# A change to a kernel

A Trainium2 kernel in raw Bass. Each change is traced through the code before it is run; then its result is given, and at the end why.

## The inputs

From the reference program:

~~~python
D_MODEL = 1024
BATCH = 1
SEQ = 256
DEPTH = 4
CHUNK = 64
N_MIXERS = 3
EPS = 1e-6
D_FF = 4 * D_MODEL
MEM_LEN = 256
X_HEADS = 4
X_HEAD_DIM = 256
X_WIDTH = X_HEADS * X_HEAD_DIM
SSM_D_INNER = 2 * D_MODEL
SSM_HEAD_DIM = 64
SSM_HEADS = SSM_D_INNER // SSM_HEAD_DIM
SSM_GROUPS = 8
SSM_HPG = SSM_HEADS // SSM_GROUPS
SSM_STATE = 128
SSM_CONV = 4
SSM_BC = SSM_GROUPS * SSM_STATE
SSM_CONV_DIM = SSM_D_INNER + 2 * SSM_BC
SSM_IN = SSM_D_INNER + SSM_CONV_DIM + SSM_HEADS + X_WIDTH
DIFF_HEADS = 8
DIFF_HEAD_DIM = 64
DIFF_V_DIM = 2 * DIFF_HEAD_DIM
DIFF_QK = DIFF_HEADS * 2 * DIFF_HEAD_DIM
DIFF_WIDTH = DIFF_HEADS * DIFF_V_DIM
DIFF_IN = 2 * DIFF_QK + DIFF_WIDTH + X_WIDTH
Q_BLOCK = 128
SGU_BLOCK = 128
SGU_GROUPS = 8
SGU_WIDTH = D_MODEL
SGU_GROUP_DIM = SGU_WIDTH // SGU_GROUPS
SGU_IN = 2 * SGU_WIDTH + X_WIDTH
N_SSM = (DEPTH + 2) // 3
N_DIFF = (DEPTH + 1) // 3
N_SGU = DEPTH // 3
kernel_name = 'hybrid_streaming_encoder_trunk'
~~~

The reference program's inputs, by name, type and shape:

~~~text
x: float32 [1, 256, 1024]
mem: float32 [1, 256, 1024]
norm_mix: float32 [4, 1024]
norm_ffn: float32 [4, 1024]
mem_norm: float32 [1024]
w_mem_kv: float32 [4, 1024, 2048]
xq_norm: float32 [4, 256]
xk_norm: float32 [4, 256]
w_ff1: float32 [4, 1024, 4096]
w_ff2: float32 [4, 4096, 1024]
w_in_ssm: float32 [2, 1024, 7200]
ssm_conv_w: float32 [2, 4, 4096]
ssm_conv_b: float32 [2, 4096]
ssm_dt_bias: float32 [2, 32]
ssm_a_log: float32 [2, 32]
ssm_d: float32 [2, 32]
ssm_gate_norm: float32 [2, 2048]
w_out_ssm: float32 [2, 3072, 1024]
w_in_diff: float32 [1, 1024, 4096]
diff_q_norm: float32 [1, 64]
diff_k_norm: float32 [1, 64]
diff_lq1: float32 [1, 64]
diff_lk1: float32 [1, 64]
diff_lq2: float32 [1, 64]
diff_lk2: float32 [1, 64]
diff_sub_norm: float32 [1, 128]
w_out_diff: float32 [1, 2048, 1024]
w_in_sgu: float32 [1, 1024, 3072]
sgu_v_norm: float32 [1, 1024]
sgu_w_s: float32 [1, 8, 128, 128]
sgu_b_s: float32 [1, 8, 128]
w_out_sgu: float32 [1, 2048, 1024]
~~~

## The kernel

This version passes the check below. Parts that the changes do not touch are left out, as marked.

~~~python
import math
from contextlib import ExitStack
import numpy as np
import concourse.bass as bass
from concourse import mybir
F32 = mybir.dt.float32
F32R = mybir.dt.float32r
I32 = mybir.dt.int32
ALU = mybir.AluOpType
ACT = mybir.ActivationFunctionType
AX = mybir.AxisListType
P = 128
D, SEQ, DEPTH, DFF = 1024, 256, 4, 4096
MEM = 256
TT = SEQ // P
XH, XD = 4, 256
DIN, SH, SG, SHD, SN, TAPS = 2048, 32, 8, 64, 128, 4
HPG = SH // SG
GW = DIN // SG
BC = SG * SN
XBC = DIN + 2 * BC
DH, DHD = 8, 64
SGG, SGW = 8, 128
EPS = 1e-6
COLS = 512
UK = 2
UNIT = UK * COLS
RING = 4
AHEAD = 4
KIND = [i % 3 for i in range(DEPTH)]
SSM, DIFF, SGU = 0, 1, 2
MIXT = {SSM: DIN // P, DIFF: D // P, SGU: D // P}
CROSS0 = 16
LAMBDA_INIT = 0.8 - 0.6 * math.exp(-0.3 * 1)
RSQRT_SEED = float(0x5F3759DF)
PC = {}
# ... lines 37 to 41 left out
NPC = _n
RW = {"dt_bias": 0, "a_log": 64, "ssm_d": 128, "lq1": 192, "lk1": 256, "lq2": 320, "lk2": 384}
NRW = 448
CN = {"ident": 0, "upto": 128, "after": 256, "dist": 384, "sgu_mask": 384 + 384}
NCN = CN["sgu_mask"] + 128
COST = {
# ... lines 48 to 55 left out
LATE = 2.0
class Job:
    def __init__(self, plan, banks, act, dve):
        self.banks, self.readers = banks, (act, dve)
        self.done = self.act = self.dve = 0
        self.before = []
        for b in banks:
            old = plan.last.get(b)
            if old is not None and old not in self.before:
                assert old.is_read(), (b, len(plan.steps))
                self.before.append(old)
            plan.last[b] = self
    def is_read(self):
        return self.done and (self.act or not self.readers[0]) and (self.dve or not self.readers[1])
    def finish(self, plan):
        plan.n_jobs += 1
        self.done = plan.n_jobs
    def read_act(self, plan):
        if self.readers[0]:
            plan.n_act += 1
            self.act = plan.n_act
    def read_dve(self, plan):
        if self.readers[1]:
            plan.n_dve += 1
            self.dve = plan.n_dve
class Plan:
    def __init__(self):
        self.steps, self.units, self.release = [], [], []
        self.n_jobs = self.n_act = self.n_dve = self.n_used = 0
        self.last, self.pair, self.misc = {}, 1, (4, 5, 6, 7)
        self.misc_at = 0
        self.threads, self.parts, self.n = [], {}, {}
        self.shared = False
        self.low_later = self.ticks = 0
        self.load, self.lo_on, self.lo_n, self.n_lo = [0.0, 0.0], [], [], [0, 0]
        self.build()
    def count(self, what):
        self.n[what] = self.n.get(what, 0) + 1
        return self.n[what]
    def step(self, kind, **kw):
        kw["kind"] = kind
        kw.setdefault("w", len(self.units))
        kw["low_later"] = self.low_later
        self.steps.append(kw)
        self.n[kind, "placed"] = self.n.get((kind, "placed"), 0) + 1
        a, d, p = COST.get(kind, (0, 0, 0))
        self.work(a, d, p)
        return kw
    def in_order(self, kind, n):
        while self.n.get((kind, "placed"), 0) < n:
            yield 1
    def work(self, act, dve, pe):
        for e, c in enumerate((act, dve)):
            self.load[e] = max(self.load[e] + c - pe, 0.0)
    def stream_job(self, act, dve):
        self.pair ^= 1
        banks = (2 * self.pair, 2 * self.pair + 1)
        self.until(lambda: all(b not in self.last or self.last[b].is_read() for b in banks))
        return Job(self, banks, act, dve)
    def misc_job(self, act, dve, read=True):
        for _ in range(len(self.misc)):
            self.misc_at += 1
            bank = self.misc[self.misc_at % len(self.misc)]
            if bank not in self.last or self.last[bank].is_read():
                break
        job = Job(self, (bank,), act, dve)
        job.finish(self)
        if read:
            job.read_act(self)
            job.read_dve(self)
        return job
    def spawn(self, thread, delay=0):
        entry = [delay, thread, len(self.units), None]
        self.threads.append(entry)
        if delay == 0:
            self.advance(entry)
        return entry
    def is_late(self, kind):
        if kind is None:
            return False
        return any(c and self.load[e] > LATE for e, c in enumerate(COST[kind][:2]))
    def advance(self, entry, early=False):
        while entry[0] <= 0 and (early or not self.is_late(entry[3])):
            try:
                said = next(entry[1])
            except StopIteration:
                self.threads.remove(entry)
                return
            entry[0], entry[3] = said if isinstance(said, tuple) else (said, None)
    def turned(self, *keys):
        return all(k in self.ready and (len(self.units) > self.ready_at[k][0] or self.ticks > self.ready_at[k][1]) for k in keys)
    def tick(self, early=False):
        self.ticks += 1
        for entry in list(self.threads):
            if early or entry[2] < len(self.units):
                entry[0] -= 1
                self.advance(entry, early)
    def until(self, there):
        for _ in range(100):
            if there():
                return
            self.tick(early=True)
        assert False
    def low_part_on(self, u):
        return 1
    def unit(self, form, src, weight, job, first, last, part, at=None, nf=0, then=None):
        u = len(self.units)
        self.units.append(weight)
# ... lines 164 to 178 left out
        self.tick()
    def block(self, form, src, weight, col, job, then):
        for n in range(4):
            self.unit(form, src, (weight, n * UK, col), job, n == 0, n == 3, self.parts[src][n], ((2 * n, 2 * n + 1),) * 2,
                      then=then if n == 3 else None)
    def evac(self, job, evac, **kw):
        job.read_act(self)
        job.read_dve(self)
        return self.step("evac", job=job, evac=evac, **kw)
    def turn(self, src, m, dst, hi, lo, gain, ready):
        job = self.misc_job(True, True)
        self.step("turn", src=src, m=m, dst=dst, hi=hi, lo=lo, gain=gain, ready=ready, job=job)
        return job
    def sum_squares(self, src, nb, x_dve=0):
        self.step("ssq", src=src, nb=nb, n=self.count("ssq"), x_dve=x_dve, rms=self.n.get("rms", 0), rms_ffn=self.n.get("rms_ffn", 0))
    def rms(self, what):
        n = self.count("rms")
        self.step("rms", what=what, n=n, ssq=self.n["ssq"])
        return n
    def rms_ffn(self):
        n = self.count("rms_ffn")
        self.step("rms_ffn", n=n, ssq=self.n["ssq"])
    def row_norm(self, job, groups, r, dst, tile, gain):
# ... lines 202 to 223 left out
        self.turning = self.spawn(rest())
    def normed(self, src, weight, col, groups, r, dst, n, gain):
        job = self.stream_job(True, True)
        self.block("nat", src, weight, col, job, lambda: self.row_norm(job, groups, r, dst, 4 * n, gain))
    def plain(self, form, src, weight, col, evac, **kw):
        job = self.stream_job(True, False)
        self.block(form, src, weight, col, job, lambda: self.evac(job, evac, **kw))
        return job
    def key(self, i, n):
        self.normed("mem", ("w_mem_kv", i), n * COLS, 2, ("m", self.r_m), "kT", n, ("xk", i))
    def value(self, i, n):
        if not self.units:
            job = self.v_act[n] = self.stream_job(True, False)
            def later():
                yield 2
                self.evac(job, "v", nb=n, r=("m", self.r_m))
            self.block("nat", "mem", ("w_mem_kv", i), (2 + n) * COLS, job, lambda: self.spawn(later()))
            return
        self.v_act[n] = self.plain("nat", "mem", ("w_mem_kv", i), (2 + n) * COLS, "v", nb=n, r=("m", self.r_m))
    def query(self, i, weight, col, n, r):
        self.normed("hT", weight, col + n * COLS, 2, r, "qT", n, ("xq", i))
# ... lines 245 to 250 left out
        job = self.misc_job(True, True, read=False)
# ... lines 252 to 267 left out
        job = self.misc_job(True, True)
        self.step("x_out", n=n, h=h, pT=pT.act, v=self.v_act[h // 2].act, job=job)
        self.parts["cross", h] = job
    def cross(self, i, spacing):
        for h in range(XH):
            while not self.turned(("kT", h // 2), ("qT", h // 2)):
                yield 1
            self.spawn(self.head(i, h))
            yield spacing
# ... lines 277 to 314 left out
    def x_norm(self, i):
        self.misc = (4, 5, 6, 7)
        for nb in range(2):
            self.sum_squares("x", nb, self.x_halves[nb])
        r = self.rms("x")
        n = self.count("xn")
        yield 2
        self.step("xn", n=n, rms=r)
        yield 2
        yield from self.x_turns(i, n)
    def x_turns(self, i, n):
        for m in range(4):
            self.parts["hT"].append(self.turn("xn", m, "hT", (2 * m, 2 * m + 1), (2 * m, 2 * m + 1), ("norm_mix", 8 * i + 2 * m), ("xn_new", n)))
            if m % 2:
                yield 1
    def accumulators(self):
        a = Job(self, (2 * self.pair ^ 2, (2 * self.pair ^ 2) + 1), False, True)
        b = Job(self, (2 * self.pair, 2 * self.pair + 1), False, True)
        return a, b
# ... lines 334 to 336 left out
        def added(job, nb):
            job.read_dve(self)
            self.step("x_add", job=job, nb=nb, r=r)
        def first_turns():
            if what == "turn":
                self.parts["hT"] = []
                for m in range(2):
                    self.parts["hT"].append(self.turn("x", m, "hT", (2 * m, 2 * m + 1), (2 * m, 2 * m + 1), (gain[0], gain[1] + 2 * m),
                                                      ("dve_free", a.dve)))
# ... lines 346 to 379 left out
        def unit(n, job, nb, last, then):
            key, tile, at = order[n]
            self.until(lambda: key in self.parts)
            self.unit("nat", "act", (name, tile, nb * COLS), job, n == 0, last, self.parts[key], at, then=then)
# ... lines 384 to 397 left out
        def relu2(job, b):
            nf = self.count("ff")
            job.read_act(self)
            job.read_dve(self)
            self.step("relu2", job=job, nf=nf, b=b)
            def rest():
                yield 1
                self.step("ff_split", nf=nf, b=b)
            self.spawn(rest())
        def up(b):
            job = Job(self, up_banks[b > 0], True, True)
            self.block("wide", "hT", ("w_ff1", i), b * COLS, job, lambda: relu2(job, b))
        def unit(b, k, job, nb, last, then):
            t0 = (4 * b + k) % 24
            self.unit("nat", "act", (("w_ff2", i), 4 * b + k, nb * COLS), job, b == 0 and k == 0, last, None, ((t0, t0 + 1),) * 2,
                      nf=i * nblk + b + 1, then=then)
        def down(b):
            if b == 0:
                acc.extend((Job(self, a_banks, False, True), Job(self, (6, 7), False, True)))
            for k in (0, 2):
                for nb in range(2):
                    unit(b, k, acc[nb], nb, False, None)
# ... lines 420 to 445 left out
        job = self.misc_job(False, True, read=False)
        job.done = 0
# ... lines 448 to 464 left out
        def conv_block(ft):
            job = self.stream_job(True, True)
            def taps():
                if 0 < ft < 16:
                    self.until(lambda: ft // 4 - 1 in xs_act)
                self.step("conv", l=l, ft=ft, half=0, job=job, n=self.count("conv"))
                self.spawn(silu(job, ft))
            self.block("feat", "hT", w, DIN + ft * P, job, taps)
        def masked(g, done):
            while self.decay_act is None:
                yield 1
            self.step("ssd_mv", g=g, l=l, n=l * SG + g, done=done)
            ready["mv", g] = True
        def weighted(g):
            while g // 2 not in xs_act or ("mv", g) not in ready or (g and ("xd", g - 1) not in ready):
                yield 1
            self.step("ssd_xd", g=g, l=l, n=l * SG + g, xs=xs_act[g // 2])
            ready["xd", g] = True
# ... lines 483 to 511 left out
        def square(g):
            n = l * SG + g
            self.step("yg_square", g=g, n=n)
            if g in (3, 5, 7):
                self.spawn(group_norm({3: (0, 1, 2, 3), 5: (4, 5), 7: (6, 7)}[g]), 1)
            yield 1
        def group_norm(gs):
            n = self.count("gn")
            self.step("group_r", what=SSM, n=n, first=gs[0] * TT, count=len(gs) * TT, squares=("yg_sq", l * SG + gs[-1] + 1))
            yield 2, "group_scale"
            for g in gs:
                k = self.count("mix")
                self.step("group_scale", g=g, gn=n)
                yield 1, "turn"
                self.parts["mix", g] = self.turn("mix", g, "act", (g, 8 + g), (g, 8 + g), ("gate", 16 * l + 2 * g), ("mix_new", k))
# ... lines 527 to 550 left out
    def dt_chain(self, i, l, job):
        job.read_dve(self)
        self.step("dt", job=job)
        yield 1
        tj = self.misc_job(False, True)
        self.step("dt_turn", l=l, n=l + 1, dtT=job.dve, job=tj)
        yield 1
        self.step("dt_soft", l=l, n=l + 1, expa=self.n["expa"])
        yield 8
        job = self.misc_job(True, False)
        self.step("decay", n=l + 1, job=job)
        self.decay_act = job.act
# ... lines 563 to 566 left out
        def lam():
            self.step("lam", n=self.count("expa"))
            yield 0
# ... lines 570 to 593 left out
        def heads():
            for h in range(DH):
                while not self.turned(("dq", h // 4), ("dk", h // 4)) or h // 4 not in dv_act:
                    yield 1
                self.spawn(one(h))
                yield 4
        def o_norm(half):
            n = self.count("gn")
            self.step("group_r", what=DIFF, n=n, first=8 * half, count=8, squares=("act_free", o_act[4 * half + 3]))
            yield 2, "o_scale"
            k = self.count("mix")
            self.step("o_scale", half=half, gn=n)
            for m in range(2 * half, 2 * half + 2):
                yield 1, "turn"
                self.parts["mix", m] = self.turn("mix", m, "act", (2 * m, 2 * m + 1), (8 + 2 * m, 9 + 2 * m), ("dsub", 0), ("mix_new", k))
# ... lines 609 to 631 left out
        def load():
            self.step("sgu_load", nf=self.n["ff"])
            yield 2
            self.step("sgu_mask")
        self.spawn(load(), 2)
        u_act = {}
        def squares(job, nb):
            yield 1
            self.step("sgu_red", nb=nb, n=nb + 1)
            if nb == 1:
                yield 1
                n = self.count("gn")
                self.step("group_r", what=SGU, n=n, first=0, count=16, squares=("sg_red", 2))
                yield 1
                for t in range(TT):
                    for nb in range(2):
                        yield 1, "sgu_scale"
                        self.step("sgu_scale", t=t, nb=nb, gn=n, last=t == 1 and nb == 1)
        def mixing():
            for half in range(2):
                jobs = []
                for t in range(TT):
                    jobs.append(self.misc_job(False, True))
                    self.step("sgu_mix", t=t, half=half, u_act=u_act[half], job=jobs[-1])
                    yield 1
                for m in range(2 * half, 2 * half + 2):
                    at = (2 * m, 2 * m + 1)
                    self.parts["mix", m] = self.turn("mix", m, "act", at, at, None, ("dve_free", jobs[-1].dve))
                    yield 1
# ... lines 661 to 677 left out
def bass_trunk(nc, A, out):
    plan = Plan()
    steps, NU = plan.steps, len(plan.units)
    ctx = ExitStack()
    with ctx:
        at = [-(-nc.sbuf_base // 64) * 64]
        def sb(name, shape, dt=F32, offset=None):
            size = -(-int(np.prod(shape[1:])) * (2 if dt == mybir.dt.bfloat16 else 4) // 32) * 32
            if offset is None:
                offset = at[0]
                at[0] += size
            return nc.alloc_sbuf_tensor_at(name, shape, dt, offset=offset)
        def here():
            return at[0]
# ... lines 692 to 702 left out
        raw = sb("raw", [P, RING, UNIT])
        w_hi_t = sb("w_hi_t", [P, RING, UNIT], F32R)
        w_lo_t = sb("w_lo_t", [P, RING, UNIT], F32R)
        mix = sb("mix", [P, TT, DIN])
        qT = sb("qT", [P, 8, SEQ])
        consts = sb("consts_sb", [P, NCN])
# ... lines 709 to 735 left out
        E = sb("E", [P, TT, HPG * P], F32, o_s2 + 4096)
# ... lines 737 to 746 left out
        def stat(n):
            cur[0] += n
            assert cur[0] <= 272
            return st[:, cur[0] - n:cur[0]]
# ... lines 751 to 764 left out
        ps = ctx.enter_context(nc.psum_tensor("ps", [P, 8, 512], F32))
        def sem(name):
            return ctx.enter_context(nc.semaphore(name))
        raw_in = [sem(f"raw_in{s}") for s in range(RING)]
        w_hi, w_used = sem("w_hi"), sem("w_used")
        w_lo = [sem("w_lo_pool"), sem("w_lo_dve")]
        job_done, act_free, dve_free = sem("job_done"), sem("act_free"), sem("dve_free")
        ident_in, gain_in, pc_in, consts_in, rows_in, x_in, stored = [sem(n) for n in ("ident_in", "gain_in", "pc_in", "consts_in", "rows_in", "x_in", "stored")]
        mem_in = [sem(f"mem_in{m}") for m in range(4)]
        zeros_in, w_half = sem("zeros_in"), sem("w_half")
        tail_done, tail_added = sem("tail_done"), sem("tail_added")
        act_chain, dve_chain = sem("act_chain"), sem("dve_chain")
        setup_done, expa_done = sem("setup_done"), sem("expa_done")
        sumsq, r_new, r_ffn_new, xn_new = sem("sumsq"), sem("r_new"), sem("r_ffn_new"), sem("xn_new")
        red_new, rn_new, pool_chain = sem("red_new"), sem("rn_new"), sem("pool_chain")
        conv_in, conv_out = sem("conv_in"), sem("conv_out")
        dt_abs, dt_exp, dt_den, adt_new = sem("dt_abs"), sem("dt_exp"), sem("dt_den"), sem("adt_new")
        mv_new, m_new, xdt_new, xw_new, yg_new, yg_sq = [sem(n) for n in ("mv_new", "m_new", "xdt_new", "xw_new", "yg_new", "yg_sq")]
        gr_new, mix_new, x_pn = sem("gr_new"), sem("mix_new"), sem("x_pn")
        d_nb, d_p, d_a = sem("d_nb"), sem("d_p"), sem("d_a")
        ff_r, ff_hi, ff_lo = sem("ff_r"), sem("ff_hi"), sem("ff_lo")
        sg_in, sg_w, sg_sq, sg_red, sg_v = sem("sg_in"), sem("sg_w"), sem("sg_sq"), sem("sg_red"), sem("sg_v")
        ready_sems = {"mem_in0": mem_in[0], "mem_in1": mem_in[1], "mem_in2": mem_in[2], "mem_in3": mem_in[3], "xn_new": xn_new, "mix_new": mix_new, "dve_free": dve_free}
        ident = consts[:, CN["ident"]:CN["ident"] + P]
        upto = consts[:, CN["upto"]:CN["upto"] + P]
        after = consts[:, CN["after"]:CN["after"] + P]
        dist = consts[:, CN["dist"]:CN["dist"] + 384]
        sgu_mask = consts[:, CN["sgu_mask"]:CN["sgu_mask"] + P]
        def col(name, k=0):
            return pc[:, PC[name] + k:PC[name] + k + 1]
        def src_view(name):
            return {"mem": mix[:, :, D:2 * D], "xn": mix[:, :, 0:D], "x": x[:, :, :], "mix": mix[:, :, :]}[name]
        mem_cols = slice(PC["mem_norm"], PC["mem_norm"] + 8)
        T = {"memT": memT, "hT": hT, "act": actT}
        R = {"m": r_m, "x": r_x}
        def gains(step):
            g = step["gain"]
            if g is None:
                return None
            if g[0] == "dsub":
                return [gsub, gsub]
            return [col(g[0], g[1]), col(g[0], g[1] + 1)]
        def turn_gains(step):
            name, i = step["gain"]
            if name == "dq":
                return [gq8, gq8]
            if name == "dk":
                return [col("dk"), col("dk")]
            if name == "xq":
                return [gx16[:, 2 * i:2 * i + 1], gx16[:, 2 * i + 1:2 * i + 2]]
            return [col("xk", 2 * i), col("xk", 2 * i + 1)]
        block = ctx.enter_context(nc.Block())
        @block.sync
        def _(sp):
            half = D // 2
            m_in = A["mem"].rearrange("a (t p) d -> p (a t) d", p=P)
            x_rows = A["x"].rearrange("a (t p) d -> p (a t) d", p=P)
            def mem_part(m):
                c = slice(m * 2 * P, (m + 1) * 2 * P)
                sp.dma_start(mix[:, :, D + c.start:D + c.stop], m_in[:, :, c]).then_inc(mem_in[m], 16)
            def weights(u):
                sp.dma_start(raw[:, u % RING, :], A["wstream"][u]).then_inc(raw_in[u % RING], 16)
            g = mem_cols
            for m in range(3):
                mem_part(m)
                weights(m)
            mem_part(3)
            weights(3)
            sp.dma_start(x[:, :, :], x_rows).then_inc(x_in, 16)
            sp.dma_start(pc[:, 0:g.start], A["percol"][:, 0:g.start]).then_inc(pc_in, 16)
            sp.dma_start(pc[:, g.stop:NPC], A["percol"][:, g.stop:NPC]).then_inc(pc_in, 16)
            sp.dma_start(rw[:, :], A["rows"].partition_broadcast(P)).then_inc(rows_in, 16)
            sp.dma_start(consts[:, P:], A["consts"][:, P:]).then_inc(consts_in, 16)
            for u in range(RING, NU):
                sp.wait_ge(w_lo[plan.lo_on[u - RING]], plan.lo_n[u - RING])
                weights(u)
            x_out = out.rearrange("a (t p) d -> p (a t) d", p=P)
            sp.wait_ge(dve_free, plan.x_halves[0])
            sp.dma_start(x_out[:, :, 0:half], x[:, :, 0:half]).then_inc(stored, 16)
            for t in range(TT):
                sp.wait_ge(tail_added, t + 1)
                sp.dma_start(x_out[:, t, half:D], x[:, t, half:D]).then_inc(stored, 16)
            sp.wait_ge(stored, 48)
        @block.gpsimd
        def _(pool):
            links = [0]
            low = [0]
            def link(ins):
                links[0] += 1
                ins.then_inc(pool_chain, 1)
                pool.wait_ge(pool_chain, links[0])
# ... lines 856 to 870 left out
            def over(a, groups, width):
                return a.unsqueeze(2).to_broadcast([P, groups, width])
            def heads(a, n=HPG):
                return a.rearrange("p (h c) -> p h c", h=n)
            def lo_to(n):
                while low[0] < min(n, NU):
                    u = low[0]
                    if plan.lo_on[u] == 0:
                        pool.wait_ge(w_hi, u + 1)
                        for h in range(2):
                            c = slice(h * COLS, (h + 1) * COLS)
                            ins = pool.tensor_tensor(w_lo_t[:, u % RING, c], raw[:, u % RING, c], w_hi_t[:, u % RING, c].bitcast(F32), ALU.subtract)
                        ins.then_inc(w_lo[0], 1)
                    low[0] += 1
            for s in steps:
                k = s["kind"]
                lo_to(s["w"] + AHEAD if k == "mm" else s["w"] + AHEAD - 1)
                if k == "rms":
                    pool.wait_ge(sumsq, s["ssq"])
                    parts = (ss_mem if s["what"] == "mem" else ss_x).rearrange("p (t n) -> p t n", t=TT)
                    link(pool.tensor_tensor(ss, parts[:, :, 0], parts[:, :, 1], ALU.add))
                    y, y2 = {"mem": (r_m, r_m2), "x": (r_x, r_x2)}[s["what"]]
                    rsqrt(y, ss, D).then_inc(r_new, 1)
                    pool.wait_ge(r_new, s["n"])
# ... lines 895 to 959 left out
        def _(pe):
            def banks_free(job):
                for b in job.before:
                    if b.act:
                        pe.wait_ge(act_free, b.act)
                    if b.dve:
                        pe.wait_ge(dve_free, b.dve)
            def split(job):
                pe.wait_ge(act_free, job.act)
                pe.wait_ge(dve_free, job.dve)
            def keep_busy(n):
                for _ in range(n):
                    pe.matmul(ps[:, 7, 0:P], nt[:, 0, 0:P], nt[:, 0, 0:P], start=True, stop=True)
            pe.wait_ge(zeros_in, 1)
            keep_busy(7)
            pe.wait_ge(ident_in, 16)
            for s in steps:
                k = s["kind"]
                if k == "mm":
                    job, u, first, last = s["job"], s["u"], s["first"], s["last"]
                    hi, lo = T[{"mem": "memT", "hT": "hT", "act": "act"}[s["src"]]]
                    if first:
                        banks_free(job)
                    if s["part"]:
                        split(s["part"])
                    if s["nf"]:
                        pe.wait_ge(ff_hi, s["nf"])
                        pe.wait_ge(ff_lo, s["nf"])
                    pe.wait_ge(w_hi, u + 1)
                    pe.wait_ge(w_lo[plan.lo_on[u]], plan.lo_n[u])
                    wh, wl = w_hi_t[:, u % RING, :], w_lo_t[:, u % RING, :]
                    if s["form"] == "nat":
                        for t in range(TT):
                            o = ps[:, job.banks[t], :]
                            tok = slice(t * P, (t + 1) * P)
                            for c in range(UK):
                                ah, al = hi[:, s["at"][0][c], tok], lo[:, s["at"][1][c], tok]
                                n = slice(c * COLS, (c + 1) * COLS)
                                pe.matmul(o, ah, wh[:, n], start=first and c == 0, stop=False)
                                pe.matmul(o, ah, wl[:, n], start=False, stop=False)
                                mm = pe.matmul(o, al, wh[:, n], start=False, stop=last and c == UK - 1)
# ... lines 1001 to 1026 left out
                    else:
                        o = ps[:, job.banks[0], 0:SEQ]
                        for kt in range(8):
                            n = slice(kt * P, (kt + 1) * P)
                            pe.matmul(o, wh[:, n], hi[:, kt, :], start=kt == 0, stop=False)
                            pe.matmul(o, wh[:, n], lo[:, kt, :], start=False, stop=False)
                            mm = pe.matmul(o, wl[:, n], hi[:, kt, :], start=False, stop=kt == 7)
                    mm.then_inc(w_used if plan.release[u][0] == "used" else job_done, 1)
                elif k == "turn":
                    banks_free(s["job"])
                    pe.wait_ge(ready_sems[s["ready"][0]], s["ready"][1])
                    src, m, b = src_view(s["src"]), s["m"], s["job"].banks[0]
                    for f in range(2):
                        for t in range(TT):
                            mm = pe.transpose(ps[:, b, f * SEQ + t * P:f * SEQ + (t + 1) * P], src[:, t, (2 * m + f) * P:(2 * m + f + 1) * P], ident)
                    mm.then_inc(job_done, 1)
                    if s["src"] == "mem" and m < 2:
                        keep_busy(7 - m)
                elif k == "nt_turn":
                    banks_free(s["job"])
                    pe.wait_ge(dve_free, s["nt"])
                    m, b = s["m"], s["job"].banks[0]
                    for f in range(2):
                        for t in range(TT):
                            mm = pe.transpose(ps[:, b, f * SEQ + t * P:f * SEQ + (t + 1) * P], nt[:, t, (2 * m + f) * P:(2 * m + f + 1) * P], ident)
                    mm.then_inc(job_done, 1)
                elif k == "dt_turn":
# ... lines 1054 to 1072 left out
                elif k == "ssd_a":
                    g, n = s["g"], s["n"]
                    jobs = s["jobs"]
                    def decays(b):
                        job = jobs["S", b]
                        banks_free(job)
                        o = ps[:, job.banks[0], :]
                        pe.matmul(o, after_r[:, :], mv_hi[:, b, :], start=True, stop=False)
                        pe.matmul(o, after_r[:, :], mv_lo[b][:, :], start=False, stop=True).then_inc(job_done, 1)
# ... lines 1082 to 1089 left out
                    banks_free(jobs["B"])
                    pe.transpose(ps[:, jobs["B"].banks[0], 0:P], bcT[:, g, 0:P], ident).then_inc(job_done, 1)
                    decays(1)
                elif k == "ssd_b":
# ... lines 1094 to 1121 left out
                elif k == "d_turn":
# ... lines 1123 to 1127 left out
                    pe.transpose(ps[:, b, P:2 * P], a[:, P:2 * P], ident)
                    pe.transpose(ps[:, b, 2 * P:3 * P], a[:, 2 * P:3 * P], ident).then_inc(job_done, 1)
                elif k == "d_av":
                    h, job = s["h"], s["job"]
# ... lines 1132 to 1178 left out
        def _(act):
            links = [0]
            cast = [0]
            def link(ins):
                links[0] += 1
                ins.then_inc(act_chain, 1)
                act.wait_ge(act_chain, links[0])
            def cast_to(n):
                while cast[0] < min(n, NU):
                    u = cast[0]
                    act.wait_ge(raw_in[u % RING], 16 * (u // RING + 1))
                    if u >= RING:
                        kind, value = plan.release[u - RING]
                        act.wait_ge(w_used if kind == "used" else job_done, value)
                        act.wait_ge(w_lo[plan.lo_on[u - RING]], plan.lo_n[u - RING])
                    if u == 0:
                        act.activation(w_hi_t[:, 0, 0:COLS], raw[:, 0, 0:COLS], ACT.Copy).then_inc(w_half, 1)
                        act.activation(w_hi_t[:, 0, COLS:UNIT], raw[:, 0, COLS:UNIT], ACT.Copy).then_inc(w_hi, 1)
                    else:
                        act.activation(w_hi_t[:, u % RING, :], raw[:, u % RING, :], ACT.Copy).then_inc(w_hi, 1)
                    cast[0] += 1
            def scale_of(s):
                if not s["r"]:
                    return lambda t: 1.0
                act.wait_ge(r_new, s["r"][1])
                return lambda t: R[s["r"][0]][:, t:t + 1]
            act.dma_start(consts[:, 0:P], A["consts"][:, 0:P]).then_inc(ident_in, 16)
            act.dma_start(pc[:, mem_cols], A["percol"][:, mem_cols]).then_inc(gain_in, 16)
            act.wait_ge(ident_in, 16)
            act.activation(junk[:, 0:P], ident, ACT.Copy).then_inc(act_chain, 1)
            links[0] += 1
            act.wait_ge(act_chain, links[0])
            act.wait_ge(gain_in, 16)
            for s in steps:
                k = s["kind"]
                cast_to(s["w"] + AHEAD if k == "mm" else s["w"] + AHEAD - 1)
                if k == "setup":
                    act.wait_ge(pc_in, 32)
                elif k == "sgu_load":
                    act.wait_ge(ff_lo, s["nf"])
                    act.dma_start(wsT[:, :, :], A["sgu_wT"]).then_inc(sg_in, 16)
                    act.dma_start(sgain[:, :], A["sgu_gain"].partition_broadcast(P)).then_inc(sg_in, 16)
# ... lines 1221 to 1226 left out
                elif k == "ssq":
# ... lines 1228 to 1239 left out
                    for t in range(TT):
                        ins = act.activation(xdt[:, s["nb"], :, :].rearrange("p t c -> p (t c)"), src_view(s["src"])[:, t, c], ACT.Square, accum_out=sums[:, 2 * t + s["nb"]:2 * t + s["nb"] + 1])
                        if t == 0:
                            link(ins)
                    ins.then_inc(sumsq, 1)
                    act.wait_ge(sumsq, s["n"])
                elif k == "turn":
                    job, hi, g = s["job"], T[s["dst"]][0], gains(s)
                    b = job.banks[0]
                    act.wait_ge(job_done, job.done)
                    for f in range(2):
                        ins = act.activation(hi[:, s["hi"][f], :], ps[:, b, f * SEQ:(f + 1) * SEQ], ACT.Copy, scale=g[f] if g else 1.0)
                    ins.then_inc(act_free, 1)
                elif k == "nt_turn":
                    dst = {"kT": kT, "qT": qT, "dq": dqT, "dk": dkT}[s["dst"]]
                    act.wait_ge(job_done, s["job"].done)
                    if s["dst"] == "qT":
                        i = s["gain"][1]
                        for f in range(2):
                            ins = act.activation(dst[:, s["tile"] + f, :], ps[:, s["job"].banks[0], f * SEQ:(f + 1) * SEQ], ACT.Copy,
                                                 scale=gx16[:, 2 * i + f:2 * i + f + 1])
                    else:
                        ins = act.activation(dst[:, s["tile"]:s["tile"] + 2, :].rearrange("p a b -> p (a b)"), ps[:, s["job"].banks[0], :], ACT.Copy,
# ... lines 1263 to 1299 left out
                elif k == "dt_turn":
                    act.wait_ge(dt_abs, s["n"])
                    act.activation(dts[1], dts[0], ACT.Exp, scale=-1.0).then_inc(dt_exp, 1)
                elif k == "decay":
                    act.wait_ge(job_done, s["job"].done)
                    act.activation(decay[:, :], ps[:, s["job"].banks[0], 0:2 * SH], ACT.Exp).then_inc(act_free, 1)
                elif k == "xs_turn":
                    for t, job in enumerate(s["jobs"]):
                        act.wait_ge(job_done, job.done)
                        act.activation(xs[:, t, s["k"] * COLS:(s["k"] + 1) * COLS], ps[:, job.banks[0], :], ACT.Copy).then_inc(act_free, 1)
                elif k == "ssd_a":
                    jobs = s["jobs"]
                    act.wait_ge(job_done, jobs["S", 0].done)
                    act.activation(E[:, 0, :], ps[:, jobs["S", 0].banks[0], :], ACT.Exp).then_inc(act_free, 1)
                    act.wait_ge(job_done, jobs["B"].done)
                    act.activation(Bn[:, :], ps[:, jobs["B"].banks[0], 0:P], ACT.Copy).then_inc(act_free, 1)
                    act.wait_ge(job_done, jobs["S", 1].done)
                    act.activation(E[:, 1, :], ps[:, jobs["S", 1].banks[0], :], ACT.Exp).then_inc(act_free, 1)
                elif k == "ssd_b":
                    job = s["jobs"]["H"]
                    act.wait_ge(job_done, job.done)
                    act.activation(hst[:, :], ps[:, job.banks[0], 0:GW], ACT.Copy).then_inc(act_free, 1)
                elif k == "yg_square":
                    act.wait_ge(yg_new, s["n"] + 1)
# ... lines 1324 to 1345 left out
                elif k == "d_turn":
                    act.wait_ge(job_done, s["job"].done)
                    act.activation(daT[:, :], ps[:, s["job"].banks[0], 0:384], ACT.Copy).then_inc(act_free, 1)
                elif k == "d_av":
                    h, job = s["h"], s["job"]
# ... lines 1351 to 1375 left out
                elif k == "x_turn":
                    act.wait_ge(job_done, s["job"].done)
                    act.activation(xpT[:, s["n"] % 2, :], ps[:, s["job"].banks[0], :], ACT.Copy).then_inc(act_free, 1)
                elif k == "x_out":
                    act.wait_ge(job_done, s["job"].done)
                    t0 = CROSS0 + 2 * s["h"]
                    act.activation(act_hi[:, t0:t0 + 2, :].rearrange("p a b -> p (a b)"), ps[:, s["job"].banks[0], :], ACT.Copy).then_inc(act_free, 1)
                elif k == "relu2":
                    job, r = s["job"], rf[s["nf"] % 2]
# ... lines 1385 to 1392 left out
                elif k == "ff_split":
                    act.wait_ge(ff_r, s["nf"])
                    t0 = 4 * s["b"] % 24
                    act.activation(act_hi[:, t0:t0 + 4, :].rearrange("p a b -> p (a b)"), rf[s["nf"] % 2][:, :], ACT.Copy).then_inc(ff_hi, 1)
            cast_to(NU)
        @block.vector
        def _(dve):
            links = [0]
            def link(ins):
                links[0] += 1
                ins.then_inc(dve_chain, 1)
                dve.wait_ge(dve_chain, links[0])
            def over(a, groups, width):
                return a.unsqueeze(2).to_broadcast([P, groups, width])
            def heads(a, n=HPG):
                return a.rearrange("p (h c) -> p h c", h=n)
            low = [0]
            def lo_to(n):
                while low[0] < min(n, NU):
                    u = low[0]
                    if u == 0:
                        for h, (s, n) in enumerate(((w_half, 1), (w_hi, 1))):
                            c = slice(h * COLS, (h + 1) * COLS)
                            dve.wait_ge(s, n)
                            ins = dve.tensor_tensor(w_lo_t[:, 0, c], raw[:, 0, c], w_hi_t[:, 0, c].bitcast(F32), ALU.subtract)
                        ins.then_inc(w_lo[1], 1)
                    elif plan.lo_on[u] == 1:
                        dve.wait_ge(w_hi, u + 1)
                        dve.tensor_tensor(w_lo_t[:, u % RING, :], raw[:, u % RING, :], w_hi_t[:, u % RING, :].bitcast(F32), ALU.subtract)\
                            .then_inc(w_lo[1], 1)
                    low[0] += 1
            dve.memset(nt[:, 0, 0:P], 0.0).then_inc(zeros_in, 1)
            dve.wait_ge(gain_in, 16)
            for s in steps:
                k = s["kind"]
                lo_to(s["w"] + AHEAD - (k != "mm") - s["low_later"])
                if k == "setup":
                    dve.wait_ge(pc_in, 32)
                    link(dve.scalar_tensor_tensor(out=gq8, in0=col("dq"), scalar=DHD ** -0.5, in1=col("dk"), op0=ALU.mult, op1=ALU.mult))
                    link(dve.scalar_tensor_tensor(out=gx16[:, :], in0=pc[:, PC["xq"]:PC["xq"] + 8], scalar=XD ** -0.5,
                                                  in1=pc[:, PC["xk"]:PC["xk"] + 8], op0=ALU.mult, op1=ALU.mult))
                    link(dve.tensor_scalar(gsub, col("dsub"), 1.0 - LAMBDA_INIT, None, ALU.mult))
# ... lines 1435 to 1448 left out
                    dve.reciprocal(r_ff, ss_f).then_inc(r_ffn_new, 1)
                elif k == "xn":
                    dve.wait_ge(r_new, s["rms"])
                    for t in range(TT):
                        ins = dve.tensor_scalar(mix[:, t, 0:D], x[:, t, :], r_x[:, t:t + 1], None, ALU.mult)
                    ins.then_inc(xn_new, 1)
                elif k == "turn":
                    job, (hi, lo), g = s["job"], T[s["dst"]], gains(s)
                    b = job.banks[0]
                    dve.wait_ge(act_free, job.act)
                    for f in range(2):
                        a, h = lo[:, s["lo"][f], :], hi[:, s["hi"][f], :].bitcast(F32)
                        if g is None:
                            ins = dve.tensor_tensor(a, ps[:, b, f * SEQ:(f + 1) * SEQ], h, ALU.subtract)
                        else:
                            ins = dve.scalar_tensor_tensor(out=a, in0=ps[:, b, f * SEQ:(f + 1) * SEQ], scalar=g[f], in1=h, op0=ALU.mult, op1=ALU.subtract)
                    ins.then_inc(dve_free, 1)
                elif k == "norm_red":
                    job, ng = s["job"], s["groups"]
                    dve.wait_ge(act_free, job.act)
                    dve.tensor_reduce(ssn[:, 0:TT * ng], nt[:, :, :].rearrange("p t (g c) -> p (t g) c", g=ng), AX.X, ALU.add).then_inc(red_new, 1)
                elif k == "norm_mul":
                    job, ng = s["job"], s["groups"]
                    dve.wait_ge(act_free, job.act)
                    dve.wait_ge(rn_new, s["n"])
                    if s["r"]:
# ... lines 1475 to 1501 left out
                    dve.tensor_copy(dtT[0:SH, :], ps[0:SH, s["job"].banks[0], 0:SEQ]).then_inc(dve_free, 1)
# ... lines 1503 to 1507 left out
                    dve.tensor_tensor(heads(acc, TT), heads(ps[:, s["job"].banks[0], 0:2 * SH], TT), bias, ALU.add).then_inc(dve_free, 1)
# ... lines 1509 to 1621 left out
                    dve.tensor_reduce(xnb[:, q:q + 2], ps[:, s["job"].banks[0], :].rearrange("p (t m) -> p t m", t=TT), AX.X, ALU.max,
                                      negate=True).then_inc(dve_free, 1)
# ... lines 1624 to 1634 left out
                elif k == "x_out":
                    dve.wait_ge(act_free, s["job"].act)
                    t0 = CROSS0 + 2 * s["h"]
                    dve.tensor_tensor(act_lo[:, t0:t0 + 2, :].rearrange("p a b -> p (a b)"), ps[:, s["job"].banks[0], :],
                                      act_hi[:, t0:t0 + 2, :].rearrange("p a b -> p (a b)").bitcast(F32), ALU.subtract).then_inc(dve_free, 1)
                elif k == "relu2":
                    job, r = s["job"], rf[s["nf"] % 2]
# ... lines 1642 to 1650 left out
                elif k == "ff_split":
                    dve.wait_ge(ff_hi, s["nf"])
                    t0 = 4 * s["b"] % 24
                    dve.tensor_tensor(act_lo[:, t0:t0 + 4, :].rearrange("p a b -> p (a b)"), rf[s["nf"] % 2][:, :],
                                      act_hi[:, t0:t0 + 4, :].rearrange("p a b -> p (a b)").bitcast(F32), ALU.subtract).then_inc(ff_lo, 1)
                elif k == "x_add":
                    job = s["job"]
# ... lines 1658 to 1677 left out
def columns(a):
    return np.ascontiguousarray(a.reshape(-1, P).T)
# ... lines 1680 to 1685 left out
    at = CN["dist"]
# ... lines 1687 to 1692 left out
def kernel(**inputs):
# ... lines 1694 to 1715 left out
    aps = {k[3:]: nc.dram_tensor(k, v.shape, F32, kind="ExternalInput").ap() for k, v in arrays.items()}
    out = nc.dram_tensor("out_0", a["x"].shape, F32, kind="ExternalOutput").ap()
# ... lines 1718 to 1721 left out
~~~

## The check

Each version is built for the chip and then run in the instruction-level simulator with its race detector on. The run must end, and the outputs must be finite and agree with the reference within bounds. A version can fail by a data race, a semaphore race, a deadlock, NaN or inf, wrong values, a read of memory that it has not written, or a refusal by the build. The simulator fills memory that was never written with NaN and refuses most reads of bytes that still belong to an earlier tile.

## Change 1, to the kernel above

~~~diff
--- before.py
+++ after.py
@@ -771,7 +771,8 @@
         job_done, act_free, dve_free = sem("job_done"), sem("act_free"), sem("dve_free")
         ident_in, gain_in, pc_in, consts_in, rows_in, x_in, stored = [sem(n) for n in ("ident_in", "gain_in", "pc_in", "consts_in", "rows_in", "x_in", "stored")]
         mem_in = [sem(f"mem_in{m}") for m in range(4)]
-        zeros_in, w_half = sem("zeros_in"), sem("w_half")
+        zeros_in, w0_in, w_half, w0_lo = sem("zeros_in"), sem("w0_in"), sem("w_half"), sem("w0_lo")
+        t0_hi, t0_lo = sem("t0_hi"), sem("t0_lo")
         tail_done, tail_added = sem("tail_done"), sem("tail_added")
         act_chain, dve_chain = sem("act_chain"), sem("dve_chain")
         setup_done, expa_done = sem("setup_done"), sem("expa_done")
@@ -825,17 +826,23 @@
             def weights(u):
                 sp.dma_start(raw[:, u % RING, :], A["wstream"][u]).then_inc(raw_in[u % RING], 16)
             g = mem_cols
-            for m in range(3):
-                mem_part(m)
-                weights(m)
+            mem_part(0)
+            sp.dma_start(raw[:, 0, 0:COLS], A["wstream"][0][:, 0:COLS]).then_inc(w0_in, 16)
+            mem_part(1)
+            sp.dma_start(raw[:, 0, COLS:UNIT], A["wstream"][0][:, COLS:UNIT]).then_inc(raw_in[0], 16)
+            weights(1)
+            mem_part(2)
+            weights(2)
             mem_part(3)
             weights(3)
             sp.dma_start(x[:, :, :], x_rows).then_inc(x_in, 16)
+            sp.wait_ge(w_lo[plan.lo_on[0]], plan.lo_n[0])
+            weights(RING)
             sp.dma_start(pc[:, 0:g.start], A["percol"][:, 0:g.start]).then_inc(pc_in, 16)
             sp.dma_start(pc[:, g.stop:NPC], A["percol"][:, g.stop:NPC]).then_inc(pc_in, 16)
             sp.dma_start(rw[:, :], A["rows"].partition_broadcast(P)).then_inc(rows_in, 16)
             sp.dma_start(consts[:, P:], A["consts"][:, P:]).then_inc(consts_in, 16)
-            for u in range(RING, NU):
+            for u in range(RING + 1, NU):
                 sp.wait_ge(w_lo[plan.lo_on[u - RING]], plan.lo_n[u - RING])
                 weights(u)
             x_out = out.rearrange("a (t p) d -> p (a t) d", p=P)
@@ -882,6 +889,9 @@
                             ins = pool.tensor_tensor(w_lo_t[:, u % RING, c], raw[:, u % RING, c], w_hi_t[:, u % RING, c].bitcast(F32), ALU.subtract)
                         ins.then_inc(w_lo[0], 1)
                     low[0] += 1
+            link(pool.memset(ident, 1.0))
+            pool.affine_select(out=ident, in_=ident, pattern=[[-1, P]], compare_op=ALU.is_equal, fill=0.0, base=0, channel_multiplier=1)\
+                .then_inc(ident_in, 1)
             for s in steps:
                 k = s["kind"]
                 lo_to(s["w"] + AHEAD if k == "mm" else s["w"] + AHEAD - 1)
@@ -972,7 +982,7 @@
                     pe.matmul(ps[:, 7, 0:P], nt[:, 0, 0:P], nt[:, 0, 0:P], start=True, stop=True)
             pe.wait_ge(zeros_in, 1)
             keep_busy(7)
-            pe.wait_ge(ident_in, 16)
+            pe.wait_ge(ident_in, 1)
             for s in steps:
                 k = s["kind"]
                 if k == "mm":
@@ -980,11 +990,30 @@
                     hi, lo = T[{"mem": "memT", "hT": "hT", "act": "act"}[s["src"]]]
                     if first:
                         banks_free(job)
-                    if s["part"]:
+                    if s["part"] and u:
                         split(s["part"])
                     if s["nf"]:
                         pe.wait_ge(ff_hi, s["nf"])
                         pe.wait_ge(ff_lo, s["nf"])
+                    if u == 0:
+                        pe.wait_ge(w_half, 1)
+                        pe.wait_ge(w0_lo, 1)
+                        for c in range(UK):
+                            if c == 0:
+                                pe.wait_ge(t0_hi, 1)
+                                pe.wait_ge(t0_lo, 1)
+                            else:
+                                split(s["part"])
+                                pe.wait_ge(w_hi, 1)
+                                pe.wait_ge(w_lo[1], 1)
+                            for t in range(TT):
+                                o, tok, n = ps[:, job.banks[t], :], slice(t * P, (t + 1) * P), slice(c * COLS, (c + 1) * COLS)
+                                ah, al = hi[:, s["at"][0][c], tok], lo[:, s["at"][1][c], tok]
+                                pe.matmul(o, ah, w_hi_t[:, 0, n], start=c == 0, stop=False)
+                                pe.matmul(o, ah, w_lo_t[:, 0, n], start=False, stop=False)
+                                mm = pe.matmul(o, al, w_hi_t[:, 0, n], start=False, stop=False)
+                        mm.then_inc(w_used, 1)
+                        continue
                     pe.wait_ge(w_hi, u + 1)
                     pe.wait_ge(w_lo[plan.lo_on[u]], plan.lo_n[u])
                     wh, wl = w_hi_t[:, u % RING, :], w_lo_t[:, u % RING, :]
@@ -1038,7 +1067,8 @@
                     src, m, b = src_view(s["src"]), s["m"], s["job"].banks[0]
                     for f in range(2):
                         for t in range(TT):
-                            mm = pe.transpose(ps[:, b, f * SEQ + t * P:f * SEQ + (t + 1) * P], src[:, t, (2 * m + f) * P:(2 * m + f + 1) * P], ident)
+                            bf = 4 if s["src"] == "mem" and m == 0 and f else b
+                            mm = pe.transpose(ps[:, bf, f * SEQ + t * P:f * SEQ + (t + 1) * P], src[:, t, (2 * m + f) * P:(2 * m + f + 1) * P], ident)
                     mm.then_inc(job_done, 1)
                     if s["src"] == "mem" and m < 2:
                         keep_busy(7 - m)
@@ -1192,7 +1222,6 @@
                         act.wait_ge(w_used if kind == "used" else job_done, value)
                         act.wait_ge(w_lo[plan.lo_on[u - RING]], plan.lo_n[u - RING])
                     if u == 0:
-                        act.activation(w_hi_t[:, 0, 0:COLS], raw[:, 0, 0:COLS], ACT.Copy).then_inc(w_half, 1)
                         act.activation(w_hi_t[:, 0, COLS:UNIT], raw[:, 0, COLS:UNIT], ACT.Copy).then_inc(w_hi, 1)
                     else:
                         act.activation(w_hi_t[:, u % RING, :], raw[:, u % RING, :], ACT.Copy).then_inc(w_hi, 1)
@@ -1202,12 +1231,13 @@
                     return lambda t: 1.0
                 act.wait_ge(r_new, s["r"][1])
                 return lambda t: R[s["r"][0]][:, t:t + 1]
-            act.dma_start(consts[:, 0:P], A["consts"][:, 0:P]).then_inc(ident_in, 16)
             act.dma_start(pc[:, mem_cols], A["percol"][:, mem_cols]).then_inc(gain_in, 16)
-            act.wait_ge(ident_in, 16)
+            act.wait_ge(ident_in, 1)
             act.activation(junk[:, 0:P], ident, ACT.Copy).then_inc(act_chain, 1)
             links[0] += 1
             act.wait_ge(act_chain, links[0])
+            act.wait_ge(w0_in, 16)
+            act.activation(w_hi_t[:, 0, 0:COLS], raw[:, 0, 0:COLS], ACT.Copy).then_inc(w_half, 1)
             act.wait_ge(gain_in, 16)
             for s in steps:
                 k = s["kind"]
@@ -1247,8 +1277,11 @@
                     job, hi, g = s["job"], T[s["dst"]][0], gains(s)
                     b = job.banks[0]
                     act.wait_ge(job_done, job.done)
+                    first = s["src"] == "mem" and s["m"] == 0
                     for f in range(2):
-                        ins = act.activation(hi[:, s["hi"][f], :], ps[:, b, f * SEQ:(f + 1) * SEQ], ACT.Copy, scale=g[f] if g else 1.0)
+                        ins = act.activation(hi[:, s["hi"][f], :], ps[:, 4 if first and f else b, f * SEQ:(f + 1) * SEQ], ACT.Copy, scale=g[f] if g else 1.0)
+                        if first and f == 0:
+                            ins.then_inc(t0_hi, 1)
                     ins.then_inc(act_free, 1)
                 elif k == "nt_turn":
                     dst = {"kT": kT, "qT": qT, "dq": dqT, "dk": dkT}[s["dst"]]
@@ -1411,17 +1444,16 @@
                 while low[0] < min(n, NU):
                     u = low[0]
                     if u == 0:
-                        for h, (s, n) in enumerate(((w_half, 1), (w_hi, 1))):
-                            c = slice(h * COLS, (h + 1) * COLS)
-                            dve.wait_ge(s, n)
-                            ins = dve.tensor_tensor(w_lo_t[:, 0, c], raw[:, 0, c], w_hi_t[:, 0, c].bitcast(F32), ALU.subtract)
-                        ins.then_inc(w_lo[1], 1)
+                        dve.wait_ge(w_hi, 1)
+                        dve.tensor_tensor(w_lo_t[:, 0, COLS:UNIT], raw[:, 0, COLS:UNIT], w_hi_t[:, 0, COLS:UNIT].bitcast(F32), ALU.subtract).then_inc(w_lo[1], 1)
                     elif plan.lo_on[u] == 1:
                         dve.wait_ge(w_hi, u + 1)
                         dve.tensor_tensor(w_lo_t[:, u % RING, :], raw[:, u % RING, :], w_hi_t[:, u % RING, :].bitcast(F32), ALU.subtract)\
                             .then_inc(w_lo[1], 1)
                     low[0] += 1
             dve.memset(nt[:, 0, 0:P], 0.0).then_inc(zeros_in, 1)
+            dve.wait_ge(w_half, 1)
+            dve.tensor_tensor(w_lo_t[:, 0, 0:COLS], raw[:, 0, 0:COLS], w_hi_t[:, 0, 0:COLS].bitcast(F32), ALU.subtract).then_inc(w0_lo, 1)
             dve.wait_ge(gain_in, 16)
             for s in steps:
                 k = s["kind"]
@@ -1455,13 +1487,19 @@
                 elif k == "turn":
                     job, (hi, lo), g = s["job"], T[s["dst"]], gains(s)
                     b = job.banks[0]
-                    dve.wait_ge(act_free, job.act)
+                    first = s["src"] == "mem" and s["m"] == 0
+                    if not first:
+                        dve.wait_ge(act_free, job.act)
                     for f in range(2):
+                        if first:
+                            dve.wait_ge(*((act_free, job.act) if f else (t0_hi, 1)))
                         a, h = lo[:, s["lo"][f], :], hi[:, s["hi"][f], :].bitcast(F32)
                         if g is None:
                             ins = dve.tensor_tensor(a, ps[:, b, f * SEQ:(f + 1) * SEQ], h, ALU.subtract)
                         else:
-                            ins = dve.scalar_tensor_tensor(out=a, in0=ps[:, b, f * SEQ:(f + 1) * SEQ], scalar=g[f], in1=h, op0=ALU.mult, op1=ALU.subtract)
+                            ins = dve.scalar_tensor_tensor(out=a, in0=ps[:, 4 if first and f else b, f * SEQ:(f + 1) * SEQ], scalar=g[f], in1=h, op0=ALU.mult, op1=ALU.subtract)
+                        if first and f == 0:
+                            ins.then_inc(t0_lo, 1)
                     ins.then_inc(dve_free, 1)
                 elif k == "norm_red":
                     job, ng = s["job"], s["groups"]
~~~

### Trace

1. The hunks in order.
   - Semaphores: `w0_in`, `w0_lo`, `t0_hi` and `t0_lo` are added.
   - SP: the unit 0 weights arrive as two halves (`w0_in`, `raw_in[0]`). `weights(RING)` is moved ahead of the `pc`, `rw` and `consts` loads, behind a wait on `w_lo`. The later loop starts at `RING + 1`.
   - Pool: `ident` is built by `memset` and `affine_select`, with `ident_in` incremented by 1.
   - PE: the `ident_in` wait becomes 1, unit 0 gets its own branch, and the second half of mem turn 0 goes to bank 4.
   - ACT: the ident DMA is removed, the first-half cast moves to the preamble, and mem turn 0 reads bank 4 and increments `t0_hi`.
   - DVE: the first-half low part moves to the preamble (`w0_lo`), and mem turn 0 waits per half and increments `t0_lo`.

2. Split load. `raw[:, 0, 0:512]` increments `w0_in` by 16, and `raw[:, 0, 512:1024]` increments `raw_in[0]` by 16. ACT waits `w0_in, 16` before casting columns 0:512. In `cast_to` it waits `raw_in[0]` at 16*(0+1)=16 before casting 512:1024. Each semaphore has one DMA in flight, so 16 means that half has landed, as the Trainium skill's DMA text on counting 16 completions requires. For u=4 the wait is 32. The second increment of `raw_in[0]` is issued only after `w_lo` reaches `lo_n[0]`, and that follows ACT's wait at 16 through `w_hi`. No other increment can meet the wait at 16.

3. Does the moved `weights(4)` overwrite slot 0 too early? Its wait is met by DVE's second-half subtract, the `ins` with `w_lo[1]`. Both ACT casts precede it: DVE waited `w_half` for the first and `w_hi, 1` for the second. DVE's own first-half read was issued earlier, and the Trainium skill gives VectorE a strict FIFO queue. In the old code too, the first-half subtract carried no `w_lo[1]` increment and the second carried it, so that hand-off is unaltered. The loop from 5 neither repeats nor skips unit 4.

4. Can the SP wait deadlock? SP holds `pc`, `rw` and most of `consts` until `w_lo` rises. DVE's chain to that increment includes `memset`, `w_half`, `gain_in`, then `lo_to` reaching u=0. `w_half` needs ACT past `ident_in` (Pool) and `w0_in` (already issued). `gain_in` comes from ACT's own DMA, queued before its waits. The increment needs `w_hi, 1`, hence `raw_in[0]`, already issued. `lo_to` runs before the body of each step, and with w=0 the limit is 4-1-`low_later`. A "setup" step before u=0's low part would wait for `pc_in`, which SP would be holding. That needs `low_later` at 3 or more there, and the later assignments to it and the step order are in left-out lines. The printed lines show no such cycle.

5. Identity. `link(pool.memset(ident, 1.0))` waits for `pool_chain` before the select, which closes the cross-core caution for Pool. The expression is p - i; equality to 0 keeps 1.0, all else gets 0.0. Destination and source are SBUF fp32, so no PSUM operand reaches Pool. The remaining `consts` load starts at column P and does not overlap. Printed waiters, PE and ACT, now both wait for 1; a wait for 16 in left-out lines cannot be excluded. `link` counts from `links[0]`, so later Pool links stay consistent.

6. Mem turn 0 on PSUM. `misc_at` starts at 0, so the first misc job takes `misc[1]`, bank 5; the next three take 6, 7, 4 if nothing else intervenes. PE writes f=0 to bank 5 and f=1 to bank 4, then increments `job_done`. MATMULs complete in program order on PE, so ACT's wait covers both. ACT reads bank 5 and increments `t0_hi`; it then reads bank 4 while DVE may read bank 5, and these are separate banks. DVE waits `act_free, job.act` before its bank 4 read. No two engines meet in a bank within this turn.

7. Who next uses bank 4? The plan does not record turn 0 as an owner of it, so mem turn 3 (bank 4 by the count above) has no `before` entry for that read. PE would write it after waiting only for `mem_in3`, unless something earlier on PE waits for turn 0. Unit 0 does: at c=1 it runs `split(s["part"])`, waiting for `act_free` and `dve_free` of the job of turn 0, both incremented after the bank 4 reads. If unit 0 precedes turn 3 in the steps, the order holds. The scheduling of the mem turns is left out (start). The `keep_busy` calls for m < 2 and the load order, mem part alternating with weights, are compatible with unit 0 coming earlier, though they do not prove it. `keep_busy` itself writes bank 7, not 4.

8. Unit 0 branch. Its job is `stream_job`, `pair` 1 flipped to 0, banks 0 and 1. At c=0 PE waits `w_half`, `w0_lo`, `t0_hi`, `t0_lo`; it reads tile 0 of hi and lo and weight columns 0:512, each written under one of those increments. At c=1 it waits for the full turn plus `w_hi, 1` and `w_lo[1], 1`, covering tile 1 and columns 512:1024. `start=c == 0` opens each bank once; c=1 accumulates. `stop=False` suits n=0 of four units. All three hi/lo products remain for each c and t.

9. Release of unit 0. The branch increments `w_used` unconditionally. The old code did so when `plan.release[0][0] == "used"`. Unit 0 is not the last of its block and finishes no job, which fits "used", though the release table is left out. ACT's cast of unit 4 waits for that value, so slot 0 of `w_hi_t` and `w_lo_t` is not overwritten before the matmuls end. The `continue` skips the old `w_hi` and `w_lo` waits, which the branch makes itself at c=1, and the old matmul body and its increment.

10. DVE operands in the changed turn. For f=0, `h` is hi tile 0, guarded by `t0_hi`; for f=1 it is tile 1, guarded by `act_free`. `in0` is the only PSUM tensor, which respects the one-PSUM-input rule. `t0_lo` goes on f=0 and `dve_free` on f=1, so no instruction carries two increments. The preamble subtract reads `w_hi_t` columns 0:512 after `w_half`, and raw columns 0:512 landed before that cast.

11. Weighing. No certain fault appears on the printed lines. The riskiest new access is the unrecorded use of bank 4. The line that closes it is `split(s["part"])` at c=1 of unit 0, provided turn 3 follows unit 0 on PE; otherwise a race on bank 4 would come first. Next come an early setup step blocking SP and an unseen `ident_in` wait for 16. The forecast is a pass.

Verdict before the run: it passes the check (chance of passing: 82 in 100).

### Result

The version passed the check. It also gave the right result on a Trainium2 chip.

## Why change 1 passed

A near version failed with a data race:

~~~text
PsumBankConflict: PSUM bank conflict (core 0): DVE READ(ps) and the earlier Activation READ(ps) both use PSUM bank 5, partitions 0-31, and nothing orders them: the earlier instruction is Activation instruction #5 and engine DVE is only synchronized with Activation instructions through #4.
Prior Instruction I-14854 : ACT Activation out=[dt.float32r@memT_hi_53_set+256:[[2048, 128], [1, 256]]] in=[dt.float32@ps_set+2816:[[4096, 128], [1, 256]], 0, dt.float32@percol_sb_63_set+65:[[451, 128], [1, 1]], 0] func=ActivationFunctionType.Copy  update:S[act_free]++1
[cut]
~~~

From that version to this one:

~~~diff
--- before.py
+++ after.py
@@ -1068,5 +1068,6 @@
                     for f in range(2):
                         for t in range(TT):
-                            mm = pe.transpose(ps[:, b, f * SEQ + t * P:f * SEQ + (t + 1) * P], src[:, t, (2 * m + f) * P:(2 * m + f + 1) * P], ident)
+                            bf = 4 if s["src"] == "mem" and m == 0 and f else b
+                            mm = pe.transpose(ps[:, bf, f * SEQ + t * P:f * SEQ + (t + 1) * P], src[:, t, (2 * m + f) * P:(2 * m + f + 1) * P], ident)
                     mm.then_inc(job_done, 1)
                     if s["src"] == "mem" and m < 2:
@@ -1279,5 +1280,5 @@
                     first = s["src"] == "mem" and s["m"] == 0
                     for f in range(2):
-                        ins = act.activation(hi[:, s["hi"][f], :], ps[:, b, f * SEQ:(f + 1) * SEQ], ACT.Copy, scale=g[f] if g else 1.0)
+                        ins = act.activation(hi[:, s["hi"][f], :], ps[:, 4 if first and f else b, f * SEQ:(f + 1) * SEQ], ACT.Copy, scale=g[f] if g else 1.0)
                         if first and f == 0:
                             ins.then_inc(t0_hi, 1)
@@ -1497,5 +1498,5 @@
                             ins = dve.tensor_tensor(a, ps[:, b, f * SEQ:(f + 1) * SEQ], h, ALU.subtract)
                         else:
-                            ins = dve.scalar_tensor_tensor(out=a, in0=ps[:, b, f * SEQ:(f + 1) * SEQ], scalar=g[f], in1=h, op0=ALU.mult, op1=ALU.subtract)
+                            ins = dve.scalar_tensor_tensor(out=a, in0=ps[:, 4 if first and f else b, f * SEQ:(f + 1) * SEQ], scalar=g[f], in1=h, op0=ALU.mult, op1=ALU.subtract)
                         if first and f == 0:
                             ins.then_inc(t0_lo, 1)
~~~

The easiest place to break is the first mem turn. This change lets DVE begin its first half on `t0_hi`, while ACT may still be evacuating the second half. With both halves in one bank, the two engines read that bank with nothing between them.

The near version did so. Its message names an ACT read at `ps_set+2816` (bank 5 starts at 2560, so this is column 256, the f=1 half) and a DVE read of bank 5, with DVE synchronized only through ACT instruction #4. Likely the DVE read is the f=0 `scalar_tensor_tensor` released by `t0_hi`.

Here `bf = 4 if s["src"] == "mem" and m == 0 and f else b` puts the second half in bank 4, and ACT and DVE use the same choice. ACT's second read is in bank 4 while DVE reads bank 5; DVE's bank 4 read waits `act_free, job.act`. In the kernel before the change, DVE's `act_free` wait preceded both halves.

The rule, that two engines' unordered reads of one bank × quadrant collide, is in the message and the Trainium skill's PSUM page. The plan does not record bank 4 for this turn; the printed guard is unit 0's `split(s["part"])`, if a later bank 4 user follows it on PE.

The trace in hindsight. The forecast was right. Step 6 decided it: bank 5 for f=0, bank 4 for f=1, and separate banks while ACT and DVE overlap. The near version's message confirms bank 5 for this turn. Steps 4, 5, 7 and 9 rested partly on left-out lines: `low_later` and step order, an unseen `ident_in` wait, the placing of mem turn 3, and the release table. The pass settles, for the simulated run, that none of these ends in a hang or a detected race. Step 11 named the unrecorded bank 4 use as the riskiest access; that use of bank 4 is what the near version lacked, though its fault was the overlap tested in step 6.

To carry over. When one PSUM evacuation is split so that a second engine starts on the first half while another engine still reads the second, check that the halves lie in different banks, and that later users of the borrowed bank are ordered after its readers.
